# A change to a kernel

A Trainium2 kernel in raw Bass. Each change is traced through the code before it is run; then its result is given, and at the end why.

## The inputs

From the reference program:

~~~python
D_MODEL = 1024
BATCH = 1
SEQ = 256
DEPTH = 1
HEAD_DIM = 64
SWA_HEADS = 8
SWA_KV_HEADS = 2
SWA_WINDOW = 128
SWA_BLOCK = 128
RNN_WIDTH = D_MODEL
RNN_BLOCKS = 16
RNN_BLOCK_WIDTH = RNN_WIDTH // RNN_BLOCKS
RNN_CONV = 4
RGLRU_C = 8.0
MOBA_HEADS = 8
MOBA_BLOCK = 256
MOBA_TOPK = 3
NUM_BUCKETS = 32
MAX_DISTANCE = 2048
D_FF = 2816
FFN_CONV = 3
RMS_EPS = 1e-6
NEG_INF = -1e30
N_BRANCH = 3
SWA_Q = SWA_HEADS * HEAD_DIM
SWA_KV = SWA_KV_HEADS * HEAD_DIM
MOBA_W = MOBA_HEADS * HEAD_DIM
IN_WIDTHS = (SWA_Q, SWA_KV, SWA_KV, RNN_WIDTH, RNN_WIDTH, MOBA_W, MOBA_W, MOBA_W, N_BRANCH * D_MODEL)
IN_OFFSETS = tuple(sum(IN_WIDTHS[:i + 1]) for i in range(len(IN_WIDTHS) - 1))
D_IN = sum(IN_WIDTHS)
D_MIX = SWA_Q + RNN_WIDTH + MOBA_W
DEPTH_2 = 2
CTX_LEN = 256
GRID_W = 64
N_MIXERS = 3
DA_HEADS = 8
DA_HEAD_DIM = 64
DA_V_DIM = 2 * DA_HEAD_DIM
ROPE_F = DA_HEAD_DIM // 4
ROPE_THETA = 10000.0
Q_BLOCK = 128
FN_GROUPS = 8
FN_GROUP_DIM = D_MODEL // FN_GROUPS
HY_ORDER = 2
def setup_inputs(seed=0):
    out = dict(first_inputs(seed))
    for name, value in second_inputs(seed + 1).items():
        if name != "x":
            out[name + "_2"] = value
    return out
def setup_inputs(seed=0):
    import zlib
    import numpy as np
    out = dict(_drawn_inputs(seed))
    spreads = {}
    factors = {'norm_mix': 4.92,
     'norm_ffn': 2.797,
     'qnorm_a': 8.0,
     'knorm_a': 8.0,
     'sinks': 8.0,
     'rnn_conv_b': 7.89,
     'rnn_gate_a_b': 8.0,
     'rnn_gate_x_b': 8.0,
     'qnorm_c': 8.0,
     'knorm_c': 8.0,
     'ffn_conv_b': 5.825,
     'norm1_g_2': 8.0,
     'norm2_g_2': 3.003,
     'attn_lq1_2': 7.038,
     'attn_lk1_2': 8.0,
     'attn_subln_g_2': 6.664,
     'fnet_b_o_2': 4.639,
     'final_g_2': 2.834}
    for name, (base, spread) in spreads.items():
        noise = np.random.default_rng([zlib.crc32(name.encode()), seed]).standard_normal(out[name].shape)
        drawn = base * np.exp(spread * noise) if base else spread * noise
        out[name] = __import__('jax').numpy.asarray(drawn.astype(out[name].dtype))
    for name, factor in factors.items():
        out[name] = (out[name] * factor).astype(out[name].dtype)
    return out
~~~

## The kernel

This version passes the check below. Parts that the changes do not touch are left out, as marked.

~~~python
import math
from contextlib import ExitStack
import numpy as np
import concourse.bass as bass
from concourse import mybir
from concourse.alu_op_type import AluOpType as ALU
F = mybir.dt.float32
R = mybir.dt.float32r
I32 = mybir.dt.int32
AF = mybir.ActivationFunctionType
AX = mybir.AxisListType.X
D = 1024
S = 256
# ... lines 14 to 18 left out
NEXP = 8
# ... lines 20 to 23 left out
C_ID, C_BO, C_J, C_ROT = 0, 128, 256, 512
# ... lines 25 to 34 left out
def constants():
# ... lines 36 to 39 left out
    for m in range(128):
        half = (m // 16) % 2
# ... lines 42 to 53 left out
    for tb in range(2):
# ... lines 55 to 72 left out
        self.sem, self.n, self.at = sem, 0, {}
    def mark(self, *key):
        self.n += 1
        self.at[key] = self.n
        return self.sem
    def now(self):
        return self.sem, self.n
    def of(self, *key):
        while key not in self.at:
            yield key
        return self.sem, self.at[key]
class Notes:
    def __init__(self):
        self.at = {}
    def note(self, key, told):
        self.at[key] = told
    def of(self, *key):
        while key not in self.at:
            yield key
        return self.at[key]
class Use:
# ... lines 94 to 99 left out
    def fill(self):
        self.fills[self.k].mark()
        self.told = self.fills[self.k].now()
        return self.told[0]
# ... lines 104 to 106 left out
        self.n, self.at, self.turn = [0] * 8, {}, {}
    def take(self, ring, *key):
        i = self.turn.get(ring, 0)
        self.turn[ring] = i + 1
        k = ring[i % len(ring)]
        u = Use(k, self.tiles[k], self.n[k], self.fills, self.drained[k])
        self.n[k] += 1
        self.at[key] = u
        return u
    def full(self, *key):
        while key not in self.at or self.at[key].told is None:
            yield key
        return self.at[key].told
class Stream:
    def __init__(self, sem, name):
        self.name, self.ys, self.steps = name, 0, []
        self.plan, self.gi, self.slot, self.use, self.prev, self.latest = [], [], [], [], [], {}
        self.raw_in = [sem(f"{name}_raw_in{i}") for i in range(NR + NX + 3)]
        self.taken, self.hi_done = Count(sem(name + "_raw_taken")), Count(sem(name + "_hi_done"))
        self.slab_done = Count(sem(name + "_slab_done"))
        self.pg = self.ag = self.vg = 0
# ... lines 128 to 137 left out
def run(*programs):
    live = {p: None for p in programs}
    idle = 0
    while live:
        for p in list(live):
            try:
                need = next(p)
                idle = idle + 1 if need == live[p] else 0
                live[p] = need
            except StopIteration:
                del live[p]
                idle = 0
        assert idle < 40, f"waits for what nobody signals: {list(live.values())}"
def build(nc, a, out):
    ctx = ExitStack()
    def sem(name):
        return ctx.enter_context(nc.semaphore("s_" + name))
    with ctx:
        pe, act, dve, pool, sp = nc.tensor, nc.scalar, nc.vector, nc.gpsimd, nc.sync
        at = [nc.sbuf_base + 31 & ~31]
# ... lines 158 to 168 left out
        X = sb("X", [128, 8, S])
# ... lines 170 to 173 left out
        macc = [sb(f"macc{i}", [128, 512]) for i in range(4)]
# ... lines 175 to 177 left out
        sqb = [sb(f"sqb{i}", [128, 512]) for i in range(3)]
        rst = [sb(f"rst{i}", [128, 512]) for i in range(2)]
        ident, bones, JJ = cst[:, C_ID:C_ID + 128], cst[:, C_BO:C_BO + 128], cst[:, C_J:C_J + 128]
        base = at[0]
        HH, HL = sb("HH", [128, 8, S], R), sb("HL", [128, 8, S], R)
# ... lines 183 to 186 left out
        mark = at[0]
# ... lines 188 to 190 left out
        SS = [sb(f"ss{i}", [128, 384]) for i in range(4)]
# ... lines 192 to 194 left out
        GW = [sb(f"gw{i}", [128, 2, 2, 128]) for i in range(2)]
        clam = sb("clam", [128, 48])
        tail = at[0]
        RT = [[sb(f"rt{i}_{n}", [128, 2, S]) for n in range(5)] for i in range(2)]
        at[0] = tail
# ... lines 200 to 205 left out
        at[0] = mark
        OH, OL = sb("OH", [128, 16, S], R), sb("OL", [128, 16, S], R)
        at[0] = max(at[0], tail)
        GT2 = sb("GT2", [128, 3, 4, S])
        at[0] = base
        HHc, HLc = sb("HHc", [128, 8, S], R), sb("HLc", [128, 8, S], R)
        HH2, HL2 = sb("HH2", [128, 8, S], R), sb("HL2", [128, 8, S], R)
        mark = at[0]
# ... lines 214 to 216 left out
        at[0] = mark
# ... lines 218 to 224 left out
        at[0] = base
        misc = sb("misc", [128, 264])
        rw = sb("rw", [128, 8, 8])
        mark = at[0]
# ... lines 229 to 233 left out
        at[0] = mark2
# ... lines 235 to 237 left out
        at[0] = mark
        onat = sb("onat", [128, 2, 1024])
        ssq = sb("ssq", [128, 16])
# ... lines 241 to 250 left out
        at[0] = mark2
# ... lines 252 to 256 left out
        TT = [sb(f"tth{i}", [128, 4, 128], R) for i in range(2)]
        TTL = [sb(f"ttl{i}", [128, 4, 128], R) for i in range(2)]
        YH, YL = sb("YH", [128, 1024], R), sb("YL", [128, 1024], R)
        HB = macc[2:4]
        banks = [ctx.enter_context(nc.psum_tensor(f"bk{i}", [128, 512], F)) for i in range(8)]
        bias_dram = nc.dram_tensor("bias_rows", (16, 384), F, kind="Internal")
        B = Banks(banks, [sem(f"filled{i}") for i in range(8)], [sem(f"drained{i}") for i in range(8)])
        N = Notes()
        sq_done, sq_read = Count(sem("squares_done")), Count(sem("squares_read"))
        rs_done = Count(sem("rstd_done"))
        xhi_done, xlo_done = Count(sem("x_hi_done")), Count(sem("x_lo_done"))
        act_step, dve_step, pool_step = Count(sem("act_step")), Count(sem("dve_step")), Count(sem("pool_step"))
        st = Stream(sem, "w")
        dma_sems = {}
        def landed(name, n):
            if name not in dma_sems:
                dma_sems[name] = [sem("in_" + name), 0]
            dma_sems[name][1] += 16 * n
            return dma_sems[name][0], dma_sems[name][1]
# ... lines 276 to 316 left out
        for (which, g), slots, _ in mplan:
# ... lines 318 to 342 left out
        steps = [(e, n) for e in range(NEXP) for n in range(7)]
        st.steps = steps
# ... lines 345 to 354 left out
        for (which, g), _, when in mplan:
# ... lines 356 to 413 left out
        def sp_weights(q, i0, i1):
            for i in range(i0, i1):
                _, _, src, nk, w = q.plan[i]
# ... lines 417 to 422 left out
        def sp_main():
            arrived, n = landed("crow", 3)
            N.note(("crow",), (arrived, n))
            for k, ap in enumerate((a["c"].rearrange("o (n p) -> (o n) p", p=128), a["c_2"].rearrange("o (n p) -> (o n) p", p=128),
                                    a["c_ctx_2"].rearrange("(n p) -> n p", p=128))):
                sp.dma_start(crow[8 * k:8 * k + 8, :], ap).then_inc(arrived, 16)
            yield from sp_weights(st, 0, 4)
            arrived, n = landed("xn", 2)
            N.note(("xn",), (arrived, n))
            for tb in range(2):
                sp.dma_start(xn[:, tb, :], a["x"][0, tb * 128:(tb + 1) * 128, :]).then_inc(arrived, 16)
            yield from sp_weights(st, 4, len(st.plan))
        def pool_main():
# ... lines 436 to 512 left out
        def take(ring, *key):
            u = B.take(ring, *key)
            if u.n:
                pe.wait_ge(*u.free())
            return u
        def slab(q, tag):
            i = q.gi[q.pg]
            assert q.plan[i][1] == tag, (q.plan[i][1], tag)
            k, nk, w = q.pg % NP, q.plan[i][3], q.plan[i][4]
            pe.wait_ge(*(yield from q.taken.of(i)))
            q.pg += 1
            return [v[:, :nk * w].rearrange("p (k n) -> p k n", k=nk) for v in (whi[k], wlo[k])] + [nk]
# ... lines 525 to 529 left out
        def three_t(o, stationary, moving, start, stop):
            (sh, sl), (mh, ml) = stationary, moving
            pe.matmul(o, sh, mh, start=start, stop=False, skip_group_check=True)
            pe.matmul(o, sl, mh, start=False, stop=False, skip_group_check=True)
            return pe.matmul(o, sh, ml, start=False, stop=stop, skip_group_check=True)
        def gemm(ring, key, tag, nslab, xh, xl, ready, last_k, halves=False):
# ... lines 536 to 538 left out
            for n in range(nslab):
                h, l, nk = yield from slab(st, tag)
                for m in range(2):
                    o = us[m].t[:, 0:S] if halves else u.t[:, m * S:(m + 1) * S]
                    for k in range(nk):
                        kk = kb + k
                        if ready and m == 0:
                            pe.wait_ge(*(yield from ready(kk)))
                        cols = slice(m * 128, (m + 1) * 128)
# ... lines 548 to 558 left out
        def gemm2(ring, keys, tags, xh, xl, ready, between=None, wait=0):
            us = [take(ring, *key) for key in keys]
            parts = []
# ... lines 562 to 564 left out
            for k in range(8):
# ... lines 566 to 568 left out
                for n, (h, l, _) in enumerate(parts):
                    for m in range(2):
                        cols = slice(m * 128, (m + 1) * 128)
# ... lines 572 to 584 left out
        def pe_mods(ring, slot, most=99):
            while due(pmod[0], slot) and pmod[0] < most:
                d, g, i, _ = mlist[pmod[0]]
# ... lines 588 to 594 left out
        def pe_stats(ring, name, c, halves=False):
# ... lines 596 to 659 left out
        def pe_z_side(t):
            if t == 1:
                u = take(Z_T, "vecs")
                for ti in (1, 2, 3):
                    pe.wait_ge(*(yield from N.of("vn", ti)))
                    tt = pe.transpose(u.t[:, ti * 128:(ti + 1) * 128], vn[ti][:, :], ident)
# ... lines 666 to 677 left out
            if t == 5:
                u = take(Z_T, "ka")
                pe.wait_ge(*(yield from N.of("KAz")))
                for j2 in range(2):
                    for r0 in (0, 64):
                        tt = pe.matmul(u.t[r0:r0 + 64, j2 * S:(j2 + 1) * S], ident[:, 64 * j2:64 * j2 + 64], SS[3][:, 0:S], start=True, stop=True)
# ... lines 684 to 691 left out
            if t >= 11 and t % 2 and t <= 17:
# ... lines 693 to 695 left out
                for w in range(2):
                    u = take(Z_T, "rg", j, w)
                    for m in range(2):
                        tt = pe.matmul(u.t[:, m * S:(m + 1) * S], GW[j % 2][:, w, m, :], RT[j % 2][0][:, m, :], start=True, stop=True)
                    tt.then_inc(u.fill(), 1)
        def pe_mixer():
            us = [take(Z_G, "z", t) for t in range(2)]
            parts = []
            for k0 in range(0, 8, 4):
                if k0:
                    yield from pe_mods(Z_T, -1)
                for t in range(2):
                    if k0 == 0:
                        parts.append((yield from slab(st, ("z", zjob[t][2]))))
                    h, l, _ = parts[t]
                    for k in range(k0, k0 + 4):
                        pe.wait_ge(*(yield from xlo_done.of("h0", k)))
                        for m in range(2):
                            cols = slice(m * 128, (m + 1) * 128)
                            tt = three(us[t].t[:, m * S:(m + 1) * S], (h[:, k, cols], l[:, k, cols]), (HH[:, k, :], HL[:, k, :]),
# ... lines 716 to 742 left out
        def pe_branches():
            for c in range(4):
                us = [take(BR_G, "br", c, g) for g in range(4 if c == 3 else 3)]
                for s_ in range(2):
                    h, l, nk = yield from slab(st, ("br", c))
                    for part in range(2):
                        g = (0, 1, 1, 2)[2 * s_ + part]
                        apart = g == 2 and c == 3
                        for m in range(2):
                            o = us[2 + m].t[:, 0:S] if apart else us[g].t[:, m * S:(m + 1) * S]
                            for k in range(4 * part, 4 * part + 4):
                                kk = 8 * s_ + k
                                if c == 0 and m == 0:
                                    pe.wait_ge(*(yield from xlo_done.of("o", kk)))
                                first, last = ((0, 3), (4, 11), (12, 15))[g]
                                cols = slice(m * 128, (m + 1) * 128)
# ... lines 759 to 774 left out
        def pe_ffn():
            for t in range(22):
# ... lines 777 to 780 left out
                if t in (2, 3, 6, 7):
# ... lines 782 to 784 left out
                    for j in range(4):
                        tt = pe.transpose(u.t[:, j * 128:(j + 1) * 128], cn[:, 0, (4 * c4 + j) * 128:(4 * c4 + j + 1) * 128], ident)
                    tt.then_inc(u.fill(), 1)
# ... lines 788 to 797 left out
        def pe_da_scores(h):
            pe.wait_ge(*(yield from dve_step.of("rope", "q", h // 2)))
            pe.wait_ge(*(yield from dve_step.of("rope", "k", h // 2)))
            for qb in range(2):
                for n in range(2):
                    u = take(A_T, "a_s", h, qb, n)
                    r0 = 64 * n
                    pe.matmul(u.t[:, :], Q2[r0:r0 + 64, h, qb * 128:qb * 128 + 128], K2[r0:r0 + 64, h, :],
                              start=True, stop=True).then_inc(u.fill(), 1)
        def pe_da_turn(h, qb):
# ... lines 808 to 811 left out
            t.then_inc(u.fill(), 1)
        def pe_da_values(h):
# ... lines 814 to 819 left out
            t.then_inc(u.fill(), 1)
        def pe_da_norm(h):
            u = take(A_T, "a_n", h)
            pe.wait_ge(*(yield from sq_done.of("a", h)))
            pe.matmul(u.t[:, 0:S], one[:, :], sqb[h % 2][:, 0:S], start=True, stop=True).then_inc(u.fill(), 1)
            N.note(("sq_free", "a", h), u.told)
        def pe_rope(key, c):
# ... lines 827 to 834 left out
            t.then_inc(u.fill(), 1)
        def pe_attention():
# ... lines 837 to 852 left out
            parts = us = None
            for unit, (kind, c, n) in enumerate(units):
                xh, xl, name = ((HHc, HLc, "hc"), (HH2, HL2, "h2"))[n]
                if n == 0 or kind == "q":
                    parts = yield from slab(st, (kind, c))
                h, l, nk = parts
                if kind == "k":
                    if n == 0:
                        us = [take(A_G, "k2", c, m) for m in range(2)]
                    for m in range(2):
                        for k in range(8):
                            if c == 0 and m == 0:
                                pe.wait_ge(*(yield from xlo_done.of(name, k)))
                            cols = slice(m * 128, (m + 1) * 128)
                            t = three(us[m].t[:, n * S:(n + 1) * S], (h[:, k, cols], l[:, k, cols]), (xh[:, k, :], xl[:, k, :]),
                                      k == 0 and n == 0, k == 7)
                elif kind == "q":
                    us = [take(A_G, "q2", c)]
                    for m in range(2):
                        for k in range(8):
                            cols = slice(m * 128, (m + 1) * 128)
# ... lines 874 to 879 left out
                if n == 1:
                    t.then_inc(st.slab_done.mark(st.pg - 1), 1)
                    for u in us:
                        u.told = st.slab_done.now()
                elif kind == "v":
                    t.then_inc(us[0].fill(), 1)
# ... lines 886 to 908 left out
        def pe_fourier():
            pe.wait_ge(*(yield from N.of("fcs")))
            for g in range(8):
# ... lines 912 to 917 left out
                t.then_inc(u.fill(), 1)
            for g in range(0, 8, 2):
# ... lines 920 to 926 left out
                t.then_inc(u.fill(), 1)
# ... lines 928 to 933 left out
        YB = (banks[6], banks[7])
        def pe_route():
# ... lines 936 to 941 left out
            t.then_inc(u.fill(), 1)
            for n, (tb, c) in enumerate(quarters):
# ... lines 944 to 946 left out
                t.then_inc(u.fill(), 1)
                if n == 0:
                    u = take(X_L, "lgt")
                    pe.wait_ge(*(yield from N.of("lt")))
                    for tb in range(2):
                        t = pe.transpose(u.t[:, 8 * tb:8 * tb + 8], LT[0:8, tb * 128:tb * 128 + 128], ident[0:8, 0:8])
                    t.then_inc(u.fill(), 1)
# ... lines 954 to 959 left out
            pe.matmul(u.t[:, 8:16], tri, ro(1, 6), start=False, stop=True).then_inc(u.fill(), 1)
        def pe_gather(q, p, ring, chunks):
# ... lines 962 to 965 left out
            for c in chunks:
# ... lines 967 to 973 left out
                t.then_inc(u.fill(), 1)
        def pe_gather_rest(q, p, ring, gate):
            u = take(ring, "ptt", q.name, p)
            for n in range(2):
                for tb in range(2):
                    t = pe.transpose(u.t[:, n * 256 + tb * 128:n * 256 + tb * 128 + 128], PB[:, tb, n * 128:(n + 1) * 128].bitcast(F), ident)
            t.then_inc(u.fill(), 1)
# ... lines 981 to 986 left out
            t.then_inc(u.fill(), 1)
        def pe_up(q, s_, p, n_in, w):
            tc = slice(n_in * 128, (n_in + 1) * 128)
            e, n = q.steps[s_]
            u = take(M_G, "up", q.name, s_, w)
            for k0 in range(2):
                h, l, nk = yield from slab(q, (("w1", "w3")[w], e, n, k0))
                for k in range(4):
                    kk = 4 * k0 + k
                    if n == 0 and w == 0 and n_in == 0:
                        pe.wait_ge(*(yield from N.of("xl", q.name, p, kk)))
                    t = three_t(u.t[:, :], (XH[p % 2][:, kk, tc], XL[p % 2][:, kk, tc]), (h[:, k, :], l[:, k, :]), kk == 0, kk == 7)
                t.then_inc(q.slab_done.mark(q.pg - 1), 1)
            u.told = q.slab_done.now()
        def pe_turn(q, s_):
            u = take(M_T, "turn", q.name, s_)
            pe.wait_ge(*(yield from N.of("h", q.name, s_)))
# ... lines 1004 to 1010 stand in the diff
                for k in (6, 7):
                    pe.wait_ge(B.drained[k], B.n[k])
# ... lines 1013 to 1018 stand in the diff
                    for half in range(2):
                        cols = slice(half * 512, (half + 1) * 512)
# ... lines 1021 to 1029 stand in the diff
            for m in range(2):
                for k, v in enumerate((YH, YL)):
                    t = pe.matmul(u.t[:, m * S:(m + 1) * S], v[:, (c + m) * 128:(c + m + 1) * 128], PTT[p % 2][:, n_in, :],
                                  start=(k == 0), stop=(k == 1))
            t.then_inc(u.fill(), 1)
        def pe_experts():
            yield from pe_gather(st, 0, X_G, range(8))
            yield from pe_gather_rest(st, 0, X_L, lambda n, tb: ro(tb, 7)[:, n:n + 1])
            for s_, (e, n) in enumerate(steps):
                p, i = divmod(s_, 14)
                yield from pe_up(st, s_, p, e % 2, 0)
# ... lines 1041 to 1047 stand in the diff
                if s_ == 2:
                    u = take(M_T, "count")
                    pe.matmul(u.t[:, 0:8], one[:, :], ro(0, 6), start=True, stop=False)
                    pe.matmul(u.t[:, 0:8], one[:, :], ro(1, 6), start=False, stop=True).then_inc(u.fill(), 1)
                if p < 3 and i in gather_at:
# ... lines 1053 to 1063 stand in the diff
            for n in range(7):
                for w in range(2):
                    yield from pe_up(q, 7 * j + n, j, 0, w)
                if n:
                    yield from pe_down(q, 7 * j + n - 1)
                yield from pe_turn(q, 7 * j + n)
            yield from pe_down(q, 7 * j + 6)
            for c in range(0, 8, 2):
                yield from pe_scatter(q, j, j, 0, c, M_T)
        def pe_main():
            yield from pe_start()
            yield from pe_mixer()
            yield from pe_branches()
            yield from pe_ffn()
            yield from pe_attention()
            yield from pe_ff2()
# ... lines 1080 to 1095 stand in the diff
            i = q.gi[g]
            n, k = q.plan[i][3] * q.plan[i][4], g % NP
            if g >= NP:
                act.wait_ge(*(yield from q.slab_done.of(g - NP)))
# ... lines 1100 to 1102 left out
        def act_square(key, src, n, ring=(0, 1, 2), view=None):
# ... lines 1104 to 1109 left out
            o = sqb[k][:, 0:n]
            act.activation(view(o) if view else o, src, AF.Square).then_inc(sq_done.mark(*key), 1)
# ... lines 1112 to 1114 left out
        def act_rstd(key, u, n, width):
            i = rn[0]
            rn[0] += 1
            r = rst[i % 2][:, 0:n]
            if i >= 2:
                act.wait_ge(*(yield from N.of("r_free", i - 2)))
            act.activation(r, u.t[:, 0:n], AF.Ln, bias=eps_c[:, 0:1], scale=1.0 / width).then_inc(u.sem, 1)
            act.wait_ge(*u.drained())
            N.at["r", *key] = i
            act.activation(r, r, AF.Exp, scale=-0.5).then_inc(rs_done.mark(*key), 1)
        def act_stat(name):
            act.wait_ge(*(yield from sq_read.of(name, 6)))
            yield from act_rstd((name,), B.at["stat", name], S, D)
        def act_modulate(name, hh, mi, g0, tt):
            for c in range(8):
# ... lines 1130 to 1132 left out
                act.activation(hh[:, c, :], tt[c // 2 % 3][:, c % 2 * S:c % 2 * S + S], AF.Identity,
# ... lines 1134 to 1136 left out
        def act_start():
            arrived, n = landed("cst", 2)
# ... lines 1139 to 1142 left out
            arrived, n = landed("vec0", len(vpairs[0]))
# ... lines 1144 to 1155 left out
            for c in range(0, 8, 2):
                act.wait_ge(*(yield from B.full("x", c)))
                u = B.at["x", c]
                act.copy(X[:, c:c + 2, :], chunks2(u.t)).then_inc(u.sem, 1)
# ... lines 1160 to 1195 left out
        def act_rnn(j, step):
            xc, ga, gx, ww, gl = RT[j % 2]
            if step == 0:
# ... lines 1199 to 1209 left out
                act.activation(gl[:, :, :], gl[:, :, :], AF.Sigmoid, scale=2.0 * math.sqrt(2.0 / math.pi)).then_inc(act_step.mark("gl", j), 1)
# ... lines 1211 to 1214 left out
                for m in range(2):
                    c = 2 * j + m
                    act.activation(ga[:, m, :], ga[:, m, :], AF.Exp, scale=clam[:, c:c + 1]).then_inc(act_step.mark("ga", j, m), 1)
# ... lines 1218 to 1229 left out
        def act_mixer():
            for t, (kind, j, col) in enumerate(zjob):
# ... lines 1232 to 1243 left out
                if kind == "xr":
                    for m in range(2):
                        c = 2 * j + m
                        act.activation(RT[j % 2][0][:, m, :], u.t[:, m * S:(m + 1) * S], AF.Identity,
                                       bias=vec("rcb")[:, c:c + 1], scale=vec("rcw")[:, 24 + c:25 + c]).then_inc(act_step.mark("xc", j, m), 1)
# ... lines 1249 to 1259 left out
                if t == 1:
                    act.wait_ge(*(yield from B.full("vecs")))
                    u = B.at["vecs",]
                    for ti in (1, 2, 3):
                        tt = act.copy(vt[ti][:, :], u.t[:, ti * 128:(ti + 1) * 128])
                    tt.then_inc(u.sem, 1)
                    for ti in (1, 2, 3):
                        N.note(("vec", ti), u.drained())
                    for k in range(2):
                        act.wait_ge(*(yield from B.full("rows", k)))
                        u = B.at["rows", k]
                        act.activation(rows[k][:, :], u.t[0:16, 0:384], AF.Copy, scale=8.0).then_inc(u.sem, 1)
# ... lines 1272 to 1302 left out
        def act_residual(name, key, c):
# ... lines 1304 to 1310 left out
            act.activation(sqb[N.at["sq", name, 6]][:, S:512], X[:, 7, :], AF.Square).then_inc(sq_done.mark(name, 7), 1)
# ... lines 1312 to 1331 left out
        def act_ffn():
            for t in range(22):
# ... lines 1334 to 1341 left out
                for m in range(2):
                    ch = 22 * which + 2 * c + m
                    act.activation(UC[t % 3][:, m, :], u.t[:, m * S:(m + 1) * S], AF.Identity,
                                   bias=vec("fcb")[:, ch:ch + 1], scale=cw(2, ch)).then_inc(act_step.mark("conv", t, m), 1)
# ... lines 1346 to 1402 left out
        def act_da_values(h):
# ... lines 1404 to 1409 left out
            act.activation(sqb[k][:, 0:S], u.t[:, 0:S], AF.Square).then_inc(sq_done.mark("a", h), 1)
# ... lines 1411 to 1546 left out
            N.note(("silu", q.name, s_), u.drained())
        def act_turned(q, s_):
            act.wait_ge(*(yield from B.full("turn", q.name, s_)))
# ... lines 1550 to 1560 stand in the diff
            yield from act_gather(st, 0, range(8), False)
            yield from act_ptt(st, 0)
            g = g_moe
# ... lines 1564 to 1569 stand in the diff
                        yield from act_silu(st, s_)
                        if s_ == 1:
                            yield from act_turned(st, 0)
                if n == 0 and e:
                    yield from act_collect(st, s_ - 1, e - 1, (e - 1) // 2, (e - 1) % 2)
                if p < 3 and i in gather_at:
# ... lines 1576 to 1582 stand in the diff
                yield from act_hi(st, g + NP)
                g += 1
            yield from act_collect(st, len(steps) - 1, 7, 3, 1)
        def act_over(q, j):
# ... lines 1587 to 1591 left out
            for n in range(7):
# ... lines 1593 to 1598 left out
                yield from act_turned(q, s_)
# ... lines 1600 to 1603 left out
        def act_main():
            yield from act_start()
            yield from act_mixer()
            yield from act_branches()
            yield from act_ffn()
            yield from act_attention()
            yield from act_ff2()
            yield from act_fourier()
            yield from act_route()
            yield from act_experts()
        def act_result():
            for half in range(2):
# ... lines 1616 to 1627 stand in the diff
            i, k = q.gi[g], g % NP
            n = q.plan[i][3] * q.plan[i][4]
            if q is st:
# ... lines 1631 to 1634 left out
        def dve_mslabs(limit):
            while vm[0] < min(limit, first_moe):
                i = vm[0]
                vm[0] += 1
                kind, tag, *_ = st.plan[i]
# ... lines 1640 to 1645 left out
                for d in dests:
                    n = mnum[d, g]
                    acc = macc[n % 4]
# ... lines 1649 to 1664 left out
        def dve_mods(slot, most=99):
            while due(bm[0], slot) and bm[0] < most:
                d, g, i, _ = mlist[bm[0]]
# ... lines 1668 to 1674 left out
        def dve_coeff(name, col, gain, d, g0):
            for g in (g0, g0 + 1):
                dve.wait_ge(*(yield from N.of("mod", d, g)))
            dve.wait_ge(*(yield from N.of("vec", vrows[gain][0])))
            dve.scalar_tensor_tensor(out=nA[:, col:col + 8], in0=modT[d][:, 4 * g0:4 * g0 + 8], scalar=1.0, in1=vec(gain),
                                     op0=ALU.add, op1=ALU.mult).then_inc(dve_step.mark("A", name), 1)
        def modulation(name, x, hh, hl, col, d, g0, tt):
            def scaled(c):
# ... lines 1683 to 1688 left out
                dve.scalar_tensor_tensor(out=tt[c // 2 % 3][:, c % 2 * S:c % 2 * S + S], in0=x[:, c, :], scalar=nA[:, col + c:col + c + 1],
                                         in1=rst[i % 2][:, 0:S], op0=ALU.mult, op1=ALU.mult).then_inc(dve_step.mark("t", name, c), 1)
# ... lines 1691 to 1826 left out
        def dve_mixer():
            for t, (kind, j, col) in enumerate(zjob):
# ... lines 1829 to 1838 left out
                if kind == "xr":
                    dve.wait_ge(*(yield from act_step.of("xc", j, 1)))
                    u, xc = B.at["z", t], RT[j % 2][0]
                    for k in (2, 1, 0):
                        for m in range(2):
                            c, d = 2 * j + m, 3 - k
                            tt = dve.scalar_tensor_tensor(out=xc[:, m, d:S], in0=u.t[:, m * S:(m + 1) * S - d],
                                                          scalar=vec("rcw")[:, 8 * k + c:8 * k + c + 1], in1=xc[:, m, d:S],
                                                          op0=ALU.mult, op1=ALU.add)
                            if k == 0 and m == 1:
                                tt.then_inc(u.sem, 1)
                            else:
                                tt.then_inc(dve_step.mark("xc", j), 1)
# ... lines 1852 to 1856 left out
                if t and zjob[t - 1][0] in gains:
                    k1, j1, _ = zjob[t - 1]
# ... lines 1859 to 1939 left out
        def dve_ffn():
            for t in range(22):
# ... lines 1942 to 1945 left out
                for k in (1, 0):
                    for m in range(2):
                        ch, d = 22 * which + 2 * c + m, 2 - k
                        tt = dve.scalar_tensor_tensor(out=uc[:, m, d:S], in0=u.t[:, m * S:(m + 1) * S - d], scalar=cw(k, ch), in1=uc[:, m, d:S],
# ... lines 1950 to 2094 left out
        def dve_norm_full(name, dst, col):
# ... lines 2096 to 2098 left out
            for c in range(8):
                dve.scalar_tensor_tensor(out=dst[:, c, :], in0=X[:, c, :], scalar=nA[:, col + c:col + c + 1],
                                         in1=rst[i % 2][:, 0:S], op0=ALU.mult, op1=ALU.mult).then_inc(dve_step.mark("t", name, c), 1)
            N.note(("r_free", i), dve_step.now())
        def dve_fourier():
# ... lines 2104 to 2111 left out
            for c in range(8):
                dve.tensor_scalar(X[:, c, :], X[:, c, :], gb[:, c:c + 1], None, ALU.add).then_inc(dve_step.mark("xb", c), 1)
# ... lines 2114 to 2128 left out
        def ro(tb, i, n=8):
# ... lines 2130 to 2219 left out
        def dve_turned(q, s_):
            dve.wait_ge(*(yield from xhi_done.of("tt", q.name, s_)))
            u = B.at["turn", q.name, s_]
# ... lines 2223 to 2230 stand in the diff
                                             op0=ALU.mult, op1=ALU.subtract)
                t.then_inc(xlo_done.mark("y" if half else "y0", q.name, y), 1)
        def dve_scatter(q, y, c):
            dve.wait_ge(*(yield from B.full("sc", q.name, y, c)))
            u = B.at["sc", q.name, y, c]
            if y == 0 and q is st:
                dve.wait_ge(*(yield from N.of("mod", 3, 10 + c // 4)))
            if y:
                dve.wait_ge(*B.at["sc", q.name, y - 1, c].drained())
            for m in range(2):
                t = dve.scalar_tensor_tensor(out=X[:, c + m, :], in0=u.t[:, m * S:(m + 1) * S], scalar=modT[3][:, 40 + c + m:41 + c + m],
                                             in1=X[:, c + m, :], op0=ALU.mult, op1=ALU.add)
                if m:
                    t.then_inc(u.sem, 1)
                    N.note(("x_moe", q.name, y, c), u.drained())
                else:
                    t.then_inc(dve_step.mark("x_moe"), 1)
# ... lines 2248 to 2287 left out
        def dve_experts():
# ... lines 2289 to 2292 left out
                N.note(("xl", "w", 0, c), u.drained())
            yield from dve_gs(st, 0)
            g = g_moe
# ... lines 2296 to 2301 stand in the diff
                        yield from dve_turned(st, 0)
                    if k == 3:
                        yield from dve_mult(st, s_)
                if n == 0 and e:
                    yield from dve_collect(st, e - 1, (e - 1) // 2, (e - 1) % 2)
                if 1 <= n <= 4 and e:
                    yield from dve_scatter(st, e - 1, 2 * n - 2)
                if 2 <= s_ < 10:
                    yield from dve_count(s_ - 2)
                if p < 3 and i == 2:
# ... lines 2312 to 2325 stand in the diff
            yield from dve_pb(q, j, lambda n, tb: ovt(n, tb, j, 0))
            yield from dve_gs(q, j)
            for n in range(7):
# ... lines 2329 to 2334 left out
                yield from dve_turned(q, s_)
# ... lines 2336 to 2338 left out
            yield from dve_collect(q, j, j, 0)
            for c in range(0, 8, 2):
                yield from dve_scatter(q, j, c)
        def dve_main():
# ... lines 2343 to 2347 left out
            yield from dve_ff2()
            yield from dve_fourier()
# ... lines 2350 to 2379 stand in the diff
                all_out]
        ends += [B.at["sc", "w", 7, c].drained() for c in range(0, 8, 2)] + [B.at["turn", "w", 55].drained()]
        for eng in (pe, act, dve, pool, sp):
# ... lines 2383 to 2385 left out
        B = Banks(banks, [sem(f"over_filled{i}") for i in range(8)], [sem(f"over_drained{i}") for i in range(8)])
        xhi_done, xlo_done, dve_step = (Count(sem(f"over_{n}")) for n in ("x_hi_done", "x_lo_done", "dve_step"))
        q.steps = [(0, n) for j in range(3) for n in range(7)]
        def over(j):
            ex = nc.sync.value_load(CI[0:1, 1 + j:2 + j], min_val=0, max_val=7)
            i0 = len(q.plan)
            for n in range(8):
# ... lines 2393 to 2397 left out
                if n:
                    for k0 in range(2):
                        r0 = (n - 1) * 512 + k0 * 256
                        src = a["moe_w2_2"][0, bass.ds(ex, 1), r0:r0 + 256, :]
                        q.add(("G", ("w2", 0, n - 1, k0), src.rearrange("a (k p) n -> p (a k) n", p=128), 2, 1024), len(q.plan) % (NR + NX))
            run(sp_weights(q, i0, len(q.plan)), pe_over(q, j), act_over(q, j), dve_over(q, j))
            done = [q.slab_done.now(), xlo_done.now(), dve_step.now()] + [B.at["sc", "over", j, c].drained() for c in range(0, 8, 2)]
            for eng in (pe, act, dve, pool, sp):
                for told in done:
                    eng.wait_ge(*told)
        def again():
# ... lines 2409 to 2415 stand in the diff
                for told in ends:
                    eng.wait_ge(*told)
# ... lines 2418 to 2420 left out
        sp.wait_ge(*all_out)
# ... lines 2422 to 2443 left out
~~~

## The check

Each version is built for the chip and then run in the instruction-level simulator with its race detector on. The run must end, and the outputs must be finite and agree with the reference within bounds. A version can fail by a data race, a semaphore race, a deadlock, NaN or inf, wrong values, a read of memory that it has not written, or a refusal by the build. The simulator fills memory that was never written with NaN and refuses most reads of bytes that still belong to an earlier tile. The race detector takes semaphore waits and drains, with what follows from them, as order. Queue order serves between TensorE's matmuls and transposes, except in the row-tile case below; on another engine it does not order a compute instruction's write after an earlier compute instruction's read, whatever the distance. It also counts as data races, when nothing orders them, two engines on one PSUM bank and 32-partition quadrant, reads included; two matmuls from different row tiles of one tiling mode into one bank and quadrant; and two Pool instructions in which different Q7 cores both read or both write the same 16 partitions, the cores being counted from each operand's start partition. A wait on an engine's compute instruction covers its earlier compute instructions. Most reads of SBUF or PSUM bytes last written under another tensor's name are refused, padding included.

## Change 1, to the kernel above

~~~diff
--- before.py
+++ after.py
@@ -1004,7 +1004,7 @@
             for j in range(4):
                 t = pe.transpose(u.t[:, j * 128:(j + 1) * 128], HB[s_ % 2][:, j * 128:(j + 1) * 128], ident)
             t.then_inc(u.fill(), 1)
-        def pe_down(q, s_):
+        def pe_down(q, s_, between=None):
             e, n = q.steps[s_]
             pe.wait_ge(*(yield from N.of("tt", q.name, s_)))
             if q is st and s_ == 0:
@@ -1013,6 +1013,8 @@
             if n == 0 and q.ys:
                 pe.wait_ge(*(yield from xlo_done.of("y", q.name, q.ys - 1)))
             for j in range(2):
+                if j and between:
+                    yield from between()
                 h, l, nk = yield from slab(q, ("w2", e, n, j))
                 for k in range(2):
                     kk = 2 * j + k
@@ -1021,9 +1023,30 @@
                         t = three_t(YB[half][:, :], (TT[s_ % 2][:, kk, :], TTL[s_ % 2][:, kk, :]), (h[:, k, cols], l[:, k, cols]),
                                     n == 0 and kk == 0, n == 6 and kk == 3)
                 t.then_inc(q.slab_done.mark(q.pg - 1), 1)
-            N.note(("y", q.name, s_), q.slab_done.now())
+            for half in range(2):
+                N.note(("y", q.name, s_, half), q.slab_done.now())
             if n == 6:
                 q.ys += 1
+        def pe_down_last(q, s_, between):
+            e, n = q.steps[s_]
+            pe.wait_ge(*(yield from N.of("tt", q.name, s_)))
+            parts = []
+            for j in range(2):
+                parts.append((yield from slab(q, ("w2", e, n, j))))
+            for half in range(2):
+                cols = slice(half * 512, (half + 1) * 512)
+                for kk in range(4):
+                    if half and kk == 3:
+                        yield from between()
+                    h, l, _ = parts[kk // 2]
+                    t = three_t(YB[half][:, :], (TT[s_ % 2][:, kk, :], TTL[s_ % 2][:, kk, :]), (h[:, kk % 2, cols], l[:, kk % 2, cols]),
+                                False, kk == 3)
+                if half == 0:
+                    t.then_inc(sq_read.mark("y half"), 1)
+                    N.note(("y", q.name, s_, 0), sq_read.now())
+            t.then_inc(q.slab_done.mark(q.pg - 1), 1)
+            N.note(("y", q.name, s_, 1), q.slab_done.now())
+            q.ys += 1
         def pe_scatter(q, y, p, n_in, c, ring):
             u = take(ring, "sc", q.name, y, c)
             pe.wait_ge(*(yield from xlo_done.of("y0" if c < 4 else "y", q.name, y)))
@@ -1041,7 +1064,9 @@
                 if s_ == 1:
                     yield from pe_turn(st, 0)
                 yield from pe_up(st, s_, p, e % 2, 1)
-                if s_:
+                if s_ == len(steps) - 1:
+                    yield from pe_down(st, s_ - 1, lambda: pe_turn(st, len(steps) - 1))
+                elif s_:
                     yield from pe_down(st, s_ - 1)
                 if e and 1 <= n <= 4:
                     yield from pe_scatter(st, e - 1, (e - 1) // 2, (e - 1) % 2, 2 * n - 2, M_T)
@@ -1053,11 +1078,17 @@
                     yield from pe_gather(st, p + 1, M_T, (gather_at[i], gather_at[i] + 1))
                 if p < 3 and i == 13:
                     yield from pe_gather_rest(st, p + 1, M_T, lambda n, tb, p=p + 1: ro(tb, 7)[:, 2 * p + n:2 * p + n + 1])
-                if s_:
+                if 0 < s_ < len(steps) - 1:
                     yield from pe_turn(st, s_)
-            yield from pe_down(st, len(steps) - 1)
-            for c in range(0, 8, 2):
-                yield from pe_scatter(st, 7, 3, 1, c, (0, 1, 2, 3, 4, 5))
+            last = lambda c: pe_scatter(st, 7, 3, 1, c, (c // 2,))
+            def first_half():
+                for c in (0, 2):
+                    yield from last(c)
+            yield from pe_down_last(st, len(steps) - 1, first_half)
+            yield from pe_result(final, 0)
+            for c in (4, 6):
+                yield from last(c)
+            yield from pe_result(final, 1)
         def pe_over(q, j):
             yield from pe_gather(q, j, M_G, range(8))
             yield from pe_gather_rest(q, j, M_T, lambda n, tb: ovt(n, tb, j, 4))
@@ -1080,16 +1111,16 @@
             yield from pe_fourier()
             yield from pe_route()
             yield from pe_experts()
-        def pe_result(final):
-            for half in range(2):
-                for tb in range(2):
-                    u = take((0, 1, 2, 3), "x_out", half, tb)
-                    for j in range(4):
-                        c = 4 * half + j
-                        if tb == 0 and c in final:
-                            pe.wait_ge(*(yield from N.of(*final[c])))
-                        t = pe.transpose(u.t[:, j * 128:(j + 1) * 128], X[:, c, tb * 128:tb * 128 + 128], ident)
-                    t.then_inc(u.fill(), 1)
+        def pe_result(final, half):
+            for tb in range(2):
+                u = take((2 * half + tb,), "x_out", half, tb)
+                for j in range(4):
+                    c = 4 * half + j
+                    if tb == 0 and c in final:
+                        pe.wait_ge(*(yield from N.of(*final[c])))
+                    t = pe.transpose(u.t[:, j * 128:(j + 1) * 128], X[:, c, tb * 128:tb * 128 + 128], ident)
+                t.then_inc(u.fill(), 1)
+        final = {c: ("x_moe", "w", 7, c) for c in range(0, 8, 2)}
         def act_hi(q, g):
             if g >= len(q.gi):
                 return
@@ -1550,11 +1581,11 @@
             u = B.at["turn", q.name, s_]
             act.copy(TT[s_ % 2][:, :, :], u.t[:, :].rearrange("p (j t) -> p j t", j=4)).then_inc(xhi_done.mark("tt", q.name, s_), 1)
         def act_collect(q, s_, y, p, n_in):
-            act.wait_ge(*(yield from N.of("y", q.name, s_)))
             act.wait_ge(*(yield from N.of("gs", q.name, p)))
             if y:
                 act.wait_ge(*(yield from B.full("sc", q.name, y - 1, 6)))
             for half in range(2):
+                act.wait_ge(*(yield from N.of("y", q.name, s_, half)))
                 sl = slice(half * 512, half * 512 + 512)
                 act.activation(YH[:, sl], YB[half][:, :], AF.Copy, scale=GS[p % 3][:, n_in:n_in + 1]).then_inc(xhi_done.mark("y", q.name, y, half), 1)
         def act_experts():
@@ -1564,6 +1595,8 @@
             for s_, (e, n) in enumerate(steps):
                 p, i = divmod(s_, 14)
                 for k in range(4 if s_ == 0 else 6):
+                    if s_ == len(steps) - 1 and k == 4:
+                        yield from act_turned(st, s_)
                     yield from act_hi(st, g + NP)
                     g += 1
                     if k == 1:
@@ -1576,7 +1609,7 @@
                     yield from act_gather(st, p + 1, (gather_at[i], gather_at[i] + 1), True)
                 if p < 3 and i == 13:
                     yield from act_ptt(st, p + 1)
-                if s_:
+                if 0 < s_ < len(steps) - 1:
                     yield from act_turned(st, s_)
             act.preload_act_table_set("natural_log_exp_and_others")
             for k in range(2):
@@ -1616,12 +1649,20 @@
                 for tb in range(2):
                     n = 2 * tb + half
                     act.wait_ge(*(yield from B.full("x_out", half, tb)))
-                    act.activation(onat[:, tb, half * 512:half * 512 + 512], B.at["x_out", half, tb].t[:, :], AF.Square,
+                    act.activation((sqb[0], sqb[1], sqb[2], rst[0])[n][:, :], B.at["x_out", half, tb].t[:, :], AF.Square,
                                    accum_out=ssq[:, n:n + 1]).then_inc(act_step.mark("o_sq", half, tb), 1)
             act.wait_ge(*(yield from dve_step.of("o_sum")))
             act.activation(ssq[:, 6:8], ssq[:, 4:6], AF.Ln, bias=eps_c[:, 0:1], scale=1.0 / D).then_inc(act_step.mark("o_ln"), 1)
             act.wait_ge(*act_step.now())
             act.activation(ssq[:, 6:8], ssq[:, 6:8], AF.Exp, scale=-0.5).then_inc(act_step.mark("o_rs"), 1)
+            act.wait_ge(*act_step.now())
+            for tb in range(2):
+                o = onat[:, tb, 512:1024]
+                act.wait_ge(*(yield from dve_step.of("o_gain", 1, tb)))
+                act.activation(o, o, AF.Copy, scale=ssq[:, 6 + tb:7 + tb]).then_inc(act_step.mark("out", tb), 1)
+                arrived, n = landed("out", 1)
+                act.wait_ge(*act_step.now())
+                act.dma_start(out[0, tb * 128:(tb + 1) * 128, 512:1024], o).then_inc(arrived, 16)
         def dve_lo(q, g):
             if g >= len(q.gi):
                 return
@@ -2223,8 +2264,8 @@
             dve.tensor_tensor(TTL[s_ % 2][:, :, :], u.t[:, :].rearrange("p (j t) -> p j t", j=4), TT[s_ % 2][:, :, :].bitcast(F),
                               ALU.subtract).then_inc(u.sem, 1)
             N.note(("tt", q.name, s_), u.drained())
-        def dve_collect(q, y, p, n_in):
-            for half in range(2):
+        def dve_collect(q, y, p, n_in, halves=(0, 1)):
+            for half in halves:
                 sl = slice(half * 512, half * 512 + 512)
                 dve.wait_ge(*(yield from xhi_done.of("y", q.name, y, half)))
                 t = dve.scalar_tensor_tensor(out=YL[:, sl], in0=YB[half][:, :], scalar=GS[p % 3][:, n_in:n_in + 1], in1=YH[:, sl].bitcast(F),
@@ -2296,6 +2337,8 @@
             for s_, (e, n) in enumerate(steps):
                 p, i = divmod(s_, 14)
                 for k in range(4 if s_ == 0 else 6):
+                    if s_ == len(steps) - 1 and k == 4:
+                        yield from dve_turned(st, s_)
                     yield from dve_lo(st, g + NP)
                     g += 1
                     if s_ == 1 and k == 1:
@@ -2312,14 +2355,15 @@
                     yield from dve_pb(st, p + 1, lambda n, tb, p=p + 1: RK[:, tb, 2 * p + n:2 * p + n + 1])
                 if p < 3 and i == 13:
                     yield from dve_gs(st, p + 1)
-                if s_:
+                if 0 < s_ < len(steps) - 1:
                     yield from dve_turned(st, s_)
             for k in range(2):
                 yield from dve_lo(st, g + NP)
                 g += 1
-            yield from dve_collect(st, 7, 3, 1)
-            for c in range(0, 8, 2):
-                yield from dve_scatter(st, 7, c)
+            for half in range(2):
+                yield from dve_collect(st, 7, 3, 1, (half,))
+                for c in (4 * half, 4 * half + 2):
+                    yield from dve_scatter(st, 7, c)
         def dve_over(q, j):
             for k in range(NP):
                 yield from dve_lo(q, q.vg + k)
@@ -2350,30 +2394,30 @@
             yield from dve_route()
             yield from dve_experts()
         def dve_result():
+            dve.wait_ge(*(yield from N.of("gain")))
+            for half in range(2):
+                for tb in range(2):
+                    dve.wait_ge(*(yield from B.full("x_out", half, tb)))
+                    dve.tensor_tensor(onat[:, tb, half * 512:half * 512 + 512], B.at["x_out", half, tb].t[:, :], macc[half][:, :],
+                                      ALU.mult).then_inc(dve_step.mark("o_gain", half, tb), 1)
             for half in range(2):
                 for tb in range(2):
                     dve.wait_ge(*(yield from act_step.of("o_sq", half, tb)))
             sv = ssq[:, 0:4].rearrange("p (b h) -> p b h", b=2)
             dve.tensor_tensor(ssq[:, 4:6].rearrange("p (b o) -> p b o", b=2), sv[:, :, 0:1], sv[:, :, 1:2], ALU.add).then_inc(dve_step.mark("o_sum"), 1)
             dve.wait_ge(*(yield from act_step.of("o_rs")))
-            dve.wait_ge(*(yield from N.of("gain")))
-            for half in range(2):
-                for tb in range(2):
-                    u = B.at["x_out", half, tb]
-                    dve.scalar_tensor_tensor(out=onat[:, tb, half * 512:half * 512 + 512], in0=u.t[:, :], scalar=ssq[:, 6 + tb:7 + tb],
-                                             in1=macc[half][:, :], op0=ALU.mult, op1=ALU.mult).then_inc(dve_step.mark("out", half, tb), 1)
+            for tb in range(2):
+                o = onat[:, tb, 0:512]
+                dve.tensor_scalar(o, o, ssq[:, 6 + tb:7 + tb], None, ALU.mult).then_inc(dve_step.mark("out", tb), 1)
         def sp_result():
-            for half in range(2):
-                for tb in range(2):
-                    arrived, n = landed("out", 1)
-                    sp.wait_ge(*(yield from dve_step.of("out", half, tb)))
-                    sp.dma_start(out[0, tb * 128:(tb + 1) * 128, half * 512:half * 512 + 512],
-                                 onat[:, tb, half * 512:half * 512 + 512]).then_inc(arrived, 16)
-        final = {c: ("x_moe", "w", 7, c) for c in range(0, 8, 2)}
+            for tb in range(2):
+                arrived, n = landed("out", 1)
+                sp.wait_ge(*(yield from dve_step.of("out", tb)))
+                sp.dma_start(out[0, tb * 128:(tb + 1) * 128, 0:512], onat[:, tb, 0:512]).then_inc(arrived, 16)
         def engine(*parts):
             for part in parts:
                 yield from part
-        run(engine(sp_main(), sp_result()), pool_main(), engine(pe_main(), pe_result(final)), engine(act_main(), act_result()),
+        run(engine(sp_main(), sp_result()), pool_main(), pe_main(), engine(act_main(), act_result()),
             engine(dve_main(), dve_result()))
         all_out = tuple(dma_sems["out"])
         ends = [st.slab_done.now(), xhi_done.now(), xlo_done.now(), dve_step.now(), act_step.now(), pool_step.now(), B.fills[3].now(), N.at["gain",],
@@ -2409,7 +2453,7 @@
             nonlocal B, dve_step, act_step
             B = Banks(banks, [sem(f"last_filled{i}") for i in range(8)], [sem(f"last_drained{i}") for i in range(8)])
             dve_step, act_step = Count(sem("last_dve_step")), Count(sem("last_act_step"))
-            run(sp_result(), pe_result({}), act_result(), dve_result())
+            run(sp_result(), engine(pe_result({}, 0), pe_result({}, 1)), act_result(), dve_result())
             sp.wait_ge(*dma_sems["out"])
         with nc.If(n_over > 0):
             for eng in (pe, act, dve, pool, sp):
~~~

### Trace

1. Hunks in order.
- `pe_down` gains `between`, run before the j=1 slab; note "y" becomes one note per half.
- `pe_down_last` is new: it holds two w2 slabs, writes banks 6 then 7, and marks `sq_read` "y half".
- `pe_experts`: turn 55 moves inside the down of step 54. The last scatters use rings (0,), (1,), (2,), (3,), interleaved with `pe_result`.
- `pe_result` works per half on bank 2*half+tb; `final` moves up.
- `act_collect` waits per half. `act_turned`/`dve_turned` for step 55 move to k == 4.
- `act_result`: squares go to sqb[0..2] and rst[0]; ACT scales onat columns 512:1024 and issues two DMAs.
- `dve_collect` takes halves; the last collect and scatter alternate by half.
- `dve_result`: a new `o_gain` multiply reads the x_out banks early; DVE then scales columns 0:512.
- `sp_result` sends half 0 only. The `run` calls are regrouped.

2. Does moving turn 55 deadlock? `steps` has 56 entries, so s_=55 is the last. PE does both `pe_up` calls, then down(54): slab j=0, then `pe_turn(55)`, which waits N "h" 55. DVE's product is issued at k == 3 (`if k == 3: yield from dve_mult`), before `dve_turned` at k == 4. ACT reaches `act_turned` at k == 4, having converted slabs up to g+NP for k=3. PE needs only slab k=4 of the step before the turn, and that conversion was queued earlier for any NP of at least 1. The turn's fill therefore arrives, and j=1's slab is the one after. No cycle is visible.

3. TT[1] is written by turned(55) while down(54) reads TT[0]. The parities differ. Down(53), the earlier reader of TT[1], precedes turn 55 on PE, and ACT waits for that turn's fill. Closed by `act.wait_ge(*(yield from B.full("turn", q.name, s_)))`.

4. `pe_down_last` marks `slab_done` once, with key pg-1, for two slabs. Who asks for key pg-2? `act_hi` asks `of(g - NP)` only while g is below `len(q.gi)`, and returns before that otherwise. These are the final two slabs, so with NP at least 2 no later slab needs the missing key. NP is left out, but holding both slabs at once needs NP of at least 2. With `start=False` on every matmul and n=6, accumulation continues what step 49's `n == 0 and kk == 0` began.

5. Is `sq_read` safe to reuse? Its other marks are in left-out lines. The name and `act_stat`'s wait point to the PE stats matmuls as its incrementer. If so, PE increments it in program order, and the half-0 wait covers earlier PE work. Nothing printed contradicts this.

6. Y banks: ACT collects half 0 from bank 6 once "y half" arrives, while PE writes bank 7. These are different banks. DVE reads bank 6 after `xhi_done.of("y", q.name, y, half)`, so it follows ACT. Half 1 is the same with bank 7. YH half 0 is overwritten by ACT for y=7 after `B.full("sc", q.name, y - 1, 6)`; PE had then finished scatter 6 of y=6.

7. Scatter c=0 takes bank 0, c=2 bank 1, c=4 bank 2, c=6 bank 3. x_out(0,0) takes bank 0, and `take` waits for its previous drain, the `u.sem` increment of `dve_scatter`. x_out(0,1) follows on bank 1, x_out(1,0) on 2 and x_out(1,1) on 3. PE waits `final[c]` for c=0,2 then 4,6. X chunks are finished before their transposes.

8. Does between() inside half 1 deadlock? Scatter 0 needs `xlo_done` "y0", from `dve_collect` half 0, which needs ACT's half 0, which needs the "y half" note. That note is set at the end of half 0, before kk == 3 of half 1. It is satisfied. ACT's half 1 wait comes after half 0's activation in the loop.

9. The early writes of onat: does its overlay still hold live data? DVE reaches `dve_result` only after `dve_scatter(st, 7, 6)`, which waits for PE's scatter 6 fill. PE reads of YH, YL, PTT and TT are behind that fill. ACT's last read of the Y bank and its YH writes were waited on through `xhi_done`. Overlaid readers are finished.

10. sqb and rst[0] as square outputs: they are float tensors of 512 columns, matching the source. ACT writes after the x_out fill, behind which PE's earlier reads lie; PE itself waited on DVE's scatters, which cover DVE's old rst reads.

11. PSUM reads of the x_out banks. ACT does `act.wait_ge(*(yield from B.full("x_out", half, tb)))`, then a Square whose source is `B.at["x_out", half, tb].t[:, :]`. DVE does `dve.wait_ge(*(yield from B.full("x_out", half, tb)))`, then a `tensor_tensor` whose in0 is the same tile, all 128 partitions and 512 columns. For half=0, tb=0 both read bank 0. What orders them? The old code read on DVE only after "o_rs", hence after every "o_sq". The new code puts the waits `act_step.of("o_sq", half, tb)` after all four `o_gain` instructions. In the other direction ACT waits for `o_sum` and for `o_gain` only after its four squares.

12. Could an indirect chain order them? DVE's last wait reaching ACT before `o_gain` is `xhi_done` y half 1, and ACT issues that before its squares, so it does not cover them. The PE fills of half 1 wait on DVE drains, not on ACT's squares. The "gain" note is an earlier event; its source is left out, but it was already present before this change and cannot depend on these squares. Bank 3 makes it plainest: both engines are released by the same x_out(1,1) fill. The Trainium skill's "PSUM — Partial Sum Buffer" states that ScalarE and VectorE reads of one bank and quadrant at once collide, reads against reads included. The finding holds for all four banks.

13. Remaining places. DVE's in-place scale of columns 0:512 follows "o_rs", which follows "o_sum", after `o_gain`, so that read-after-write is ordered. ACT's Copy waits for its own Exp through `act_step.now()` and for `o_gain` 1,tb. Its DMA waits for the Copy. The "out" semaphore gets four increments of 16 from two queues, and only the total of 64 is waited for. The operands are legal: one PSUM input for `tensor_tensor`, and both DMA queues HWDGE with SBUF to DRAM.

14. Weighing: the slab, turn, semaphore and overlay changes all close. The unordered ACT and DVE reads of x_out banks 0 to 3 do not, on any schedule, because no wait joins them. The arithmetic itself would be right, so the race report is the expected first failure: a data race through a PSUM bank conflict.

Verdict before the run: it fails with a data race (chance of passing: 4 in 100).

### Result

The version failed with a data race.

~~~text
PsumBankConflict: PSUM bank conflict (core 0): DVE READ(bk0) and the earlier Activation READ(bk0) both use PSUM bank 0, partitions 0-31, and nothing orders them: the earlier instruction is Activation instruction #1181 and engine DVE is only synchronized with Activation instructions through #1180.
Prior Instruction I-21891 : ACT Activation wait:S[s_filled0]>=13 out=[dt.float32@sqb0_77_set:[[512, 128], [1, 512]], dt.float32@ssq_175_set:[[16, 128], [1, 1]]] in=[dt.float32@bk0_set:[[512, 128], [1, 512]], 0, 1, 0] func=ActivationFunctionType.Square  update:S[s_act_step]++1
Current Instruction I-21904 : DVE TensorTensor wait:S[s_filled0]>=13 out=[dt.float32@onat_174_set:[[2048, 128], [1, 512]]] in=[dt.float32@bk0_set:[[512, 128], [1, 512]], dt.float32@macc0_70_set:[[512, 128], [1, 512]]] op=AluOpType.mult  update:S[s_dve_step]++1
~~~

## Trying a fix

Steps 11 and 12 found it. The message is its half 0, tb 0 case: ACT's Square into `sqb0`, instruction #1181, and DVE's `o_gain` multiply by `macc0` both wait only for `s_filled0` at 13. DVE is synchronized with ACT through #1180, one short. All four multiplies need the matching `o_sq` wait first.

~~~diff
--- before.py
+++ after.py
@@ -2399,4 +2399,5 @@
                 for tb in range(2):
                     dve.wait_ge(*(yield from B.full("x_out", half, tb)))
+                    dve.wait_ge(*(yield from act_step.of("o_sq", half, tb)))
                     dve.tensor_tensor(onat[:, tb, half * 512:half * 512 + 512], B.at["x_out", half, tb].t[:, :], macc[half][:, :],
                                       ALU.mult).then_inc(dve_step.mark("o_gain", half, tb), 1)
~~~

Each multiply now follows the Square on its own bank, in the first run and in `again` alike. The four squares wait only for PE fills, and ACT asks for `o_sum` and `o_gain` after them, so no cycle arises. The gain multiply still precedes the rstd. What the first fault may hide is the later part: the new writes of `onat` over left-out overlays, ACT's in-place Copy, and its DMAs. Their printed waits look complete. Chance of passing: 88 in 100.

The patched version passed the check.

The run confirms the added wait in the simulator; the patched version was not run on a chip. The patch cures the fault, since each multiply now follows the Square of its own bank. It gives up the unordered reads of one bank, but a multiply may still overlap a later Square on another bank. The later loop of `o_sq` waits in `dve_result` is now redundant. The forecast's remark on `onat` overlays rests on left-out lines.

## Why change 1 failed

Under the check, ScalarE and VectorE reads of one PSUM bank and 32-partition quadrant need an order between them. The Trainium skill's "PSUM — Partial Sum Buffer" agrees for the chip: reads that meet there raise `PSUM_COLLISION`, and mostly return wrong data. A chip run would be harmed whenever the two reads overlap (not run). Before change 1, DVE read the x_out tiles only after "o_rs", behind every square.

The trace in hindsight. The verdict before the run was right. Step 11 decided it by setting the two fill waits side by side, and step 12 closed the indirect paths. Step 5 guessed at unseen `sq_read` marks. Steps 9 and 10 rest partly on left-out overlay and `rst` lines, and step 4 on a left-out `NP`. The failure alone does not settle those doubts. The patched version keeps those parts and passes, so in the simulator they hold. Step 13's total of 64 recounts correctly for the first run as four increments of 16, but its "only" is false: `again` calls `landed("out", 1)` four more times and waits for 128. Its ordering of the scale in place holds through `o_sum`.

To carry over. When a change moves an engine's access to a PSUM tile, check that completion waits, direct or through other engines, order it against every access to the same bank and quadrant by another engine, reads included. A shared wait on the TensorE fill orders neither reader against the other.
